# A change to a kernel

A Trainium2 kernel in raw Bass. Each change is traced through the code before it is run; then its result is given, and at the end why.

## The inputs

From the reference program:

~~~python
D_MODEL = 2048
BATCH = 1
SEQ = 1024
DEPTH = 1
CHUNK = 64
N_MEM = 256
EPS = 1e-6
A_HEADS = 16
A_KV_HEADS = 2
A_HEAD_DIM = 64
WINDOW = 128
WINDOW_CHUNKS = WINDOW // CHUNK
A_WIDTH = A_HEADS * A_HEAD_DIM
B_HEADS = 4
B_HEAD_DIM = 128
B_WIDTH = B_HEADS * B_HEAD_DIM
IDX_HEADS = 4
IDX_DIM = 64
TOPK_MAX = 256
Q_BLOCK = 128
C_HEADS = 4
C_HEAD_DIM = 128
C_WIDTH = C_HEADS * C_HEAD_DIM
MIX_WIDTH = A_WIDTH + B_WIDTH + C_WIDTH
N_BUCKETS = 32
MAX_DISTANCE = 1024
N_BIAS_HEADS = A_HEADS + B_HEADS
SPLIT_SIZES = (A_WIDTH, A_KV_HEADS * A_HEAD_DIM, A_KV_HEADS * A_HEAD_DIM,
               B_WIDTH, B_WIDTH, B_WIDTH,
               IDX_HEADS * IDX_DIM, IDX_DIM, IDX_HEADS,
               C_WIDTH, MIX_WIDTH)
IN_WIDTH = sum(SPLIT_SIZES)
kernel_name = "hybrid_chunk_causal_swa_dsa_memory_block"
_drawn_inputs = setup_inputs
def setup_inputs(seed: int = 0) -> dict:
    key = jax.random.key(seed)
    ks = jax.random.split(key, 10)
    f32 = jnp.float32
    x = jax.random.normal(ks[0], (BATCH, SEQ, D_MODEL), f32)
    mem = jax.random.normal(ks[1], (BATCH, N_MEM, D_MODEL), f32)
    g_norm = 1.0 + 0.01 * jax.random.normal(ks[2], (DEPTH, D_MODEL), f32)
    w_in = jax.random.normal(ks[3], (DEPTH, D_MODEL, IN_WIDTH), f32) * D_MODEL ** -0.5
    sinks = jax.random.normal(ks[4], (DEPTH, A_HEADS), f32)
    rel_bias = 0.5 * jax.random.normal(ks[5], (N_BUCKETS, N_BIAS_HEADS), f32)
    g_mem = 1.0 + 0.01 * jax.random.normal(ks[6], (DEPTH, D_MODEL), f32)
    w_mem_kv = jax.random.normal(ks[7], (DEPTH, D_MODEL, 2 * C_WIDTH), f32) * D_MODEL ** -0.5
    w_out = jax.random.normal(ks[8], (DEPTH, MIX_WIDTH, D_MODEL), f32) * MIX_WIDTH ** -0.5
    g_final = 1.0 + 0.01 * jax.random.normal(ks[9], (D_MODEL,), f32)
    return {"x": x, "mem": mem, "g_norm": g_norm, "w_in": w_in, "sinks": sinks,
            "rel_bias": rel_bias, "g_mem": g_mem, "w_mem_kv": w_mem_kv,
            "w_out": w_out, "g_final": g_final}
def setup_inputs(seed=0):
    import zlib
    import numpy as np
    out = dict(_drawn_inputs(seed))
    spreads = {}
    factors = {'g_norm': 8.0, 'sinks': 8.0, 'g_mem': 8.0, 'g_final': 5.571}
    for name, (base, spread) in spreads.items():
        noise = np.random.default_rng([zlib.crc32(name.encode()), seed]).standard_normal(out[name].shape)
        drawn = base * np.exp(spread * noise) if base else spread * noise
        out[name] = __import__('jax').numpy.asarray(drawn.astype(out[name].dtype))
    for name, factor in factors.items():
        out[name] = (out[name] * factor).astype(out[name].dtype)
    return out
~~~

## The kernel

This version passes the check below. Parts that the changes do not touch are left out, as marked.

~~~python
import math
from contextlib import ExitStack
import concourse.bass as bass
from concourse import mybir
F32 = mybir.dt.float32
F32R = mybir.dt.float32r
BF16 = mybir.dt.bfloat16
ALU = mybir.AluOpType
ACT = mybir.ActivationFunctionType
AX = mybir.AxisListType
P = 128
SEQ, D = 1024, 2048
# ... lines 13 to 16 left out
CHUNK = 64
TOPK = 256
ROUNDS = TOPK // 8
# ... lines 20 to 29 left out
C_CQ, C_GATE = 3140, 3652
IKW = 68
MEM_TILES = 8
T_AK, T_AV, T_IQ, T_IK, T_Q0 = 8, 9, 10, 12, 13
T_LOOP = 14
T_B = T_LOOP + 24
T_BHEAD = T_B + 2
# ... lines 37 to 42 stand in the diff
def bucket_edges():
    half, exact = NBUCKET // 2, NBUCKET // 4
    def bucket(rel):
        n = abs(rel)
        if n < exact:
            b = n
        else:
            b = min(half - 1, exact + int(math.log(n / exact) / math.log(MAXDIST / exact) * (half - exact)))
        return b + (half if rel > 0 else 0)
    out, first = [], -(SEQ - 1)
    for rel in range(-(SEQ - 1) + 1, P + 1):
        if rel == P or bucket(rel) != bucket(first):
            out.append((first, rel, bucket(first)))
            first = rel
# ... lines 57 to 59 left out
class Semaphores:
    def __init__(self, sem):
# ... lines 62 to 84 left out
        self.tr_lo = sem("tr_lo")
        self.w_high = sem("w_high")
        self.w_low = sem("w_low")
        self.w_used = sem("w_used")
        self.pg_free = sem("pg_free")
        self.pq_free = sem("pq_free")
        self.stage_ready = sem("stage_ready")
# ... lines 92 to 97 stand in the diff
        self.idx_ready = sem("idx_ready")
        self.relu_ready = sem("relu_ready")
        self.idx_added = sem("idx_added")
        self.isc_done = sem("isc_done")
        self.isc_st0 = sem("isc_st0")
        self.isc_st1 = sem("isc_st1")
        self.mask_done = sem("mask_done")
# ... lines 105 to 108 left out
        self.gate_exp = sem("gate_exp")
# ... lines 110 to 113 left out
        self.memkv_ready = sem("memkv_ready")
# ... lines 115 to 126 left out
        self.y_high = sem("y_high")
        self.y_low = sem("y_low")
# ... lines 129 to 144 left out
def hybrid_layer(nc, x, mem, g_norm, w_in, sinks, rel_bias, g_mem, w_mem_kv, w_out, g_final, out):
    ctx = ExitStack()
    with ctx:
# ... lines 148 to 165 left out
        KB = 1024
# ... lines 167 to 201 left out
        x_raw = at("x_raw", [P, 2, D], F32, R4)
        q0 = at("q0", [P, SEQ], F32, R4)
        gate_last = at("gate_last", [P, SEQ], F32, R4)
        q1 = at("q1", [P, SEQ], F32, R4 + 4 * KB)
        bk1 = at("bk1", [P, SEQ], F32, R4 + 8 * KB)
        ak = at("ak", [P, SEQ], F32, R4 + 12 * KB)
# ... lines 208 to 217 left out
        sg = at("sg", [P, SEQ], F32, R5 + 12 * KB)
        gf_b = at("gf_b", [P, D], F32, R5)
        R6 = take(6 * KB)
        k_hh = [at("k_hh0", [P, SEQ], F32R, R4 + 4 * KB), at("k_hh1", [P, SEQ], F32R, R5)]
        k_ll = [at("k_ll0", [P, SEQ], F32R, R4 + 8 * KB), at("k_ll1", [P, SEQ], F32R, R5 + 4 * KB)]
# ... lines 223 to 249 left out
        masked = at("masked", [CHUNK, CHUNK], F32, take(256))
        assert end[0] <= nc.sbuf_usable_end, (end[0], nc.sbuf_usable_end)
        def pb(name):
            return ctx.enter_context(nc.psum_tensor(name, [P, 2, 512], F32))
        PG, PQ, L, TO = pb("PG"), pb("PQ"), pb("L"), pb("TO")
        PROJ = (PG, PQ)
        T, O = TO[:, 0, :], TO[:, 1, :]
        bank = [t[:, i, :] for t in (PG, PQ, L, TO) for i in range(2)]
        def half_rows(e):
            return slice(CHUNK * e, CHUNK * e + CHUNK)
        ST_K0, ST_IQ, ST_IK, ST_K1 = 2, (4, 6), 8, 10
# ... lines 261 to 267 left out
        def wide(t):
            return t[:, :, :].rearrange("p a b -> p (a b)")
        s = Semaphores(lambda n: ctx.enter_context(nc.semaphore(n)))
        w_loaded = [ctx.enter_context(nc.semaphore(f"w_loaded{i}")) for i in range(4)]
        x_loaded = [ctx.enter_context(nc.semaphore(f"x_loaded{i}")) for i in range(2)]
        xres_loaded = [ctx.enter_context(nc.semaphore(f"xres_loaded{i}")) for i in range(4)]
        y_loaded = [ctx.enter_context(nc.semaphore(f"y_loaded{i}")) for i in range(15)]
        proj_free = (s.pg_free, s.pq_free)
# ... lines 276 to 283 left out
        def _(sp):
            def chunk(n, c, src, k=4, width=P, first=False):
                if not first:
                    sp.wait_ge(s.w_low, n - 3)
                dst = w_raw[:, c, 0:512].rearrange("p (k n) -> p k n", k=k)[:, :, 0:width]
                sp.dma_start(dst, src).then_inc(w_loaded[c], 16)
            def tile(t, view, col, width=P, first=False):
                for c in range(4):
                    chunk(4 * t + c, c, view[c, :, :, bass.ds(col, width)], width=width, first=first)
# ... lines 293 to 295 left out
            sp.dma_start(x_raw[:, 0, :], x_v[0]).then_inc(x_loaded[0], 16)
            sp.dma_start(gx_b[:, :], g_norm[0:1, :].to_broadcast([P, D])).then_inc(s.gx_loaded, 16)
            tile(0, w_mem_v, 0, first=True)
            sp.dma_start(x_raw[:, 1, :], x_v[1]).then_inc(x_loaded[1], 16)
            with sp.Fori(0, NB // 2 - 1) as i:
                for e in range(2):
                    sp.wait_ge(s.turned, 8 + 8 * i + 4 * e + 4)
                    sp.dma_start(x_raw[:, e, :], x_v[2 * i + 2 + e]).then_inc(x_loaded[e], 16)
# ... lines 304 to 306 left out
            sp.wait_ge(s.w_used, 4 * MEM_TILES)
# ... lines 308 to 325 left out
            neg_src = masked[:, :].rearrange("p (o k) -> p o k", o=1).to_broadcast([CHUNK, AH, CHUNK])
            ta_w = ta_dram.rearrange("h p k -> p h k")
            sp.dma_start(ta_w[0:CHUNK, :, 192:256], neg_src).then_inc(s.ta_done, 16)
            sp.dma_start(ta_w[CHUNK:P, :, 0:CHUNK], neg_src).then_inc(s.ta_done, 16)
            tile(T_IK, w_in_v, C_IK, width=IKW)
            tile(T_Q0, w_in_v, C_CQ)
            with sp.Fori(0, 3) as i:
# ... lines 333 to 341 left out
            with sp.Fori(0, 7) as i:
# ... lines 343 to 350 left out
            with sp.Fori(0, 3) as h:
                tile(T_BHEAD + 4 * h, w_in_v, C_GATE + 8 * P + h * P)
                tile(T_BHEAD + 4 * h + 1, w_in_v, C_BQ + P + h * P)
                tile(T_BHEAD + 4 * h + 2, w_in_v, C_BK + P + h * P)
                tile(T_BHEAD + 4 * h + 3, w_in_v, C_BV + P + h * P)
            tile(T_BHEAD + 12, w_in_v, C_GATE + 11 * P)
# ... lines 357 to 365 left out
            def out_chunk(q, m, col):
                chunk(N_OUT + 16 * q + m, m % 4, w_out_v[mix_tile(m), :, bass.ds(col, 512)], k=1, width=512)
            for m in range(16):
# ... lines 369 to 371 left out
                if m < 15:
                    if m % 4 == 0:
                        sp.wait_ge(s.w_used, 4 * T_ALL - 4 + m // 4 + 1)
# ... lines 375 to 390 left out
            with sp.Fori(1, 3) as n:
                out_loads(3 + n, n * 512 - 512, 1)
            for m in range(16):
                if m == 8:
                    load_residual(6, 1024, 1)
                for u in range(2):
                    chunk(N_TAIL + 2 * m + u, (2 * m + u) % 4, w_out_v[mix_tile(m), :, bass.ds(1024 + 512 * u, 512)],
                          k=1, width=512)
            load_residual(7, 1536, 1)
        @block.gpsimd
        def _(pool):
# ... lines 402 to 405 left out
            def low(n, c):
                pool.wait_ge(s.w_high, n + 1)
                pool.tensor_tensor(w_lo[:, c, :], w_raw[:, c, :], w_hi[:, c, :].bitcast(F32), ALU.subtract)\
# ... lines 409 to 411 left out
            with pool.Fori(0, T_LOOP) as t:
                for c in range(4):
                    low(4 * t + c + 3, (c + 3) % 4)
            def normalise(g, b, kind):
                pool.wait_ge(s.recip_ready, g + 1)
                if kind == "A":
# ... lines 418 to 426 left out
            def gated(m, pg_count):
                pool.wait_ge(s.ot_copied, 8 * m + 8)
                pool.wait_ge(s.pg_free, pg_count)
                pool.tensor_tensor(yf[:, :], oT[:, :], sg[:, :], ALU.mult).then_inc(s.yf_ready, 1)
                pool.wait_ge(s.y_free, 32 * m + 32)
                pool.tensor_tensor(yhi_s[:, :], oT[:, :], sg[:, :], ALU.mult).then_inc(s.y_high, 1)
            def y_low(m):
                pool.wait_ge(s.y_high, m + 1)
                pool.tensor_tensor(ylo_s[:, :], yf[:, :], yhi_s[:, :].bitcast(F32), ALU.subtract)\
                    .then_inc(s.y_low, 1)
            def mix(m, kind):
                for slot in range(16):
                    if slot % 2 == 0:
                        low(4 * T_LOOP + 8 * m + slot // 2 + 3, (slot // 2 + 3) % 4)
                    if 0 <= slot - SHIFT[kind] - 1 < NB:
                        b = slot - SHIFT[kind] - 1
                        normalise(8 * m + b, b, kind)
                    if slot == 13:
                        gated(m, m + 8)
                    if slot == 15:
# ... lines 447 to 452 stand in the diff
                low(n + 3, (n + 3) % 4)
            def head(h, pos, last=False):
                m = 12 + h
                for slot in range(24 if last else 32):
                    if slot % 2 == 0 and slot < (8 if last else 32):
                        low(4 * T_BHEAD + 16 * h + slot // 2 + 3, (slot // 2 + 3) % 4)
# ... lines 459 to 467 left out
                else:
                    gated(m, 21 + 2 * h)
                    y_low(m)
            def y_last(half):
# ... lines 472 to 474 left out
                pool.tensor_tensor(yf[:, cols], oT[:, cols], sg[:, cols], ALU.mult).then_inc(s.yf_ready, 1)
                pool.wait_ge(s.y_high, 16 + half)
                pool.tensor_tensor(y_lo[:, 15, cols], yf[:, cols], y_hi[:, 15, cols].bitcast(F32), ALU.subtract)\
                    .then_inc(s.y_low, 1)
            with pool.Fori(0, BH - 1) as h:
# ... lines 480 to 482 left out
            with pool.Fori(N_OUT // 4 + 5, N_TAIL // 4) as t:
                for c in range(4):
                    low(4 * t + c, c)
            for n in range(32):
                pool.wait_ge(s.w_high, N_TAIL + n + 1)
                hi, lo = tail_chunk(n)
                pool.tensor_tensor(lo, w_raw[:, n % 4, :], hi.bitcast(F32), ALU.subtract).then_inc(s.w_low, 1)
# ... lines 490 to 496 left out
        def _(act):
            def norm_root(j, e, raw):
                act.activation(sq_junk[:, :], raw, ACT.Square, accum_out=ssq[:, e:e + 1]).then_inc(s.sq_done, 1)
                act.wait_ge(s.ms_done, j + 1)
                act.activation(rms[:, e:e + 1], ms[:, e:e + 1], ACT.Sqrt).then_inc(s.rt_done, 1)
            def norm_high(j, dst, col):
                for kg in range(4):
                    act.wait_ge(s.turned, 4 * j + kg + 1)
                    act.activation(dst[:, 4 * kg:4 * kg + 4, bass.ds(col, P)],
                                   norm_bank(j, kg).rearrange("p (k t) -> p k t", k=4), ACT.Copy).then_inc(s.tr_hi, 1)
            act.wait_ge(s.mem_loaded0, 16)
            norm_root(0, 0, mem_raw[:, 0, :])
            act.wait_ge(s.mem_loaded1, 16)
            norm_root(1, 1, mem_raw[:, 1, :])
            norm_high(0, memT_hi, 0)
            act.wait_ge(x_loaded[0], 16)
            norm_root(2, 0, x_raw[:, 0, :])
            norm_high(1, memT_hi, P)
            act.wait_ge(x_loaded[1], 16)
            norm_root(3, 1, x_raw[:, 1, :])
            def high(t, c, first=False):
                act.wait_ge(w_loaded[c], 16 * t + 16)
                if not first:
                    act.wait_ge(s.w_used, 4 * t + c - 3)
                act.activation(w_hi[:, c, :], w_raw[:, c, :], ACT.Copy).then_inc(s.w_high, 1)
# ... lines 522 to 524 left out
                else:
                    high(t + 1, c - 1)
            for c in range(4):
                high(0, c, first=True)
            def tile_highs(t, first=0):
                for c in range(first, 4):
                    highs_ahead(t, c)
# ... lines 532 to 542 stand in the diff
                    x_high(i, e)
                    next_highs(i, e)
                    act.wait_ge(s.w_used, 4 * t + 4)
                    act.activation(mk[:, bass.ds(t, 1), :].rearrange("p o n -> p (o n)"), PROJ[e][:, 0, 0:NMEM],
                                   ACT.Copy).then_inc(proj_free[e], 1)
            def mem_value(t):
                act.wait_ge(s.v_turned, t - 3)
                act.activation(mv[:, :, t - 4, :], PROJ[t % 2][:, 0, 0:NMEM].rearrange("p (k d) -> p k d", k=2),
                               ACT.Copy).then_inc(proj_free[t % 2], 1)
            for t in range(4, MEM_TILES):
# ... lines 553 to 555 left out
                next_highs(t // 2, t % 2, root=t < 6)
                act.wait_ge(s.w_used, 4 * t + 4)
                act.activation(mv_stage[:, :], PROJ[t % 2][:, 0, 0:NMEM], ACT.Copy).then_inc(s.stage_ready, 1)
# ... lines 559 to 561 left out
            act.wait_ge(s.w_used, 4 * T_AK + 4)
            act.activation(ak[:, :], wide(PG), ACT.Copy).then_inc(s.pg_free, 1)
            act.wait_ge(s.pg_free, T_AK // 2 + 1)
            def high_twice(dst, src):
                for e in range(2):
                    act.activation(dst[half_rows(e), :], src, ACT.Copy).then_inc(s.stack_high, 1)
            def high_pair(dst, src):
                for e in range(2):
                    act.activation(dst[e][half_rows(e), :], src[half_rows(e), :], ACT.Copy).then_inc(s.stack_high, 1)
            high_twice(k_hh[0], ak[0:CHUNK, :])
            tile_highs(T_AV)
            act.wait_ge(s.w_used, 4 * T_AV + 4)
            act.activation(av_stage[:, :], wide(PQ), ACT.Copy).then_inc(s.stage_ready, 1)
# ... lines 575 to 577 left out
            act.activation(av[:, :, :].rearrange("p k d -> p (k d)"), wide(PQ), ACT.Copy).then_inc(s.pq_free, 1)
            for e in range(2):
                t = T_IQ + e
                tile_highs(t, 2 if e == 0 else 0)
                act.wait_ge(s.w_used, 4 * t + 4)
                high_pair(iq_hl[2 * e:2 * e + 2], wide(PROJ[e]))
            tile_highs(T_IK)
            act.wait_ge(s.w_used, 4 * T_IK + 4)
            high_twice(ik_hh, wide(PG)[0:CHUNK, :])
            act.wait_ge(s.vb_stored, 16)
# ... lines 588 to 594 stand in the diff
                        act.wait_ge(s.idx_added, u - 1)
                    src = wide(L if u % 2 == 0 else TO)
                    act.activation(relu_s[:, u % 2, 0:P * (b + 1)], src[:, 0:P * (b + 1)], ACT.Relu, scale=0.125)\
                       .then_inc(s.relu_ready, 1)
                    if u % 4 == 1 and b > 2:
                        store_scores(act, b - 1)
                if slot % 2 == 0:
                    highs_ahead(T_Q0, slot // 2)
            def gate_exp(m, t):
                act.wait_ge(s.w_used, 4 * t + 4)
                act.activation(sg[:, :], wide(PG), ACT.Exp, scale=-1.0).then_inc(s.gate_exp, 1)
            def probs(g, b, kind):
                act.wait_ge(s.neg_ready, g + 1)
                if kind == "A":
                    k0 = P if b == 0 else 0
                    for e in range(2):
                        v = SA[:, b % 3, e, k0:257]
                        last = act.activation(v, v, ACT.Exp, scale=A_SCALE, bias=neg[:, b, e:e + 1],
                                              accum_out=den[:, b, e:e + 1])
                elif kind == "C":
                    last = act.activation(SA[:, b % 3, 0, 0:NMEM], L[:, b % 2, 0:NMEM], ACT.Exp, scale=BC_SCALE,
                                          bias=neg[:, b, 0:1], accum_out=den[:, b, 0:1])
                else:
                    v = SB[:, b % 2, 0:P * (b + 1)]
                    last = act.activation(v, v, ACT.Exp, scale=BC_SCALE, bias=neg[:, b, 0:1],
                                          accum_out=den[:, b, 0:1])
                last.then_inc(s.probs_ready, 1)
            def turned_probs(g, b, kind):
                act.wait_ge(s.pt_ready, g + 1)
                a, z = (0, 256) if kind == "C" else (256 if b == 0 else 0, 512)
                act.activation((PT if kind == "C" else PT_A)[:, a:z], T[:, a:z], ACT.Copy).then_inc(s.pt_copied, 1)
            def head_out(g, b):
                act.wait_ge(s.ot_ready, g + 1)
                act.activation(oT[:, P * b:P * b + P], O[:, 0:P], ACT.Copy).then_inc(s.ot_copied, 1)
            def y_row(dst, m):
                return dst[bass.ds(m, 1), :, :].rearrange("o p t -> (o p) t").bitcast(F32)
            def y_store(m):
# ... lines 632 to 638 stand in the diff
                else:
                    high_pair(q_hl, wide(PQ))
                o = SHIFT[kind]
                for slot in range(17):
                    if slot == 3 and not first:
                        y_store(m - 1)
                    if slot == 0 and kind == "C":
                        act.activation(mk_now[:, :], mk[:, bass.ds(m, 1), :].rearrange("p o n -> p (o n)"), ACT.Copy)
                        act.activation(mv_now[:, :, :], mv[:, :, bass.ds(m, 1), :].rearrange("p k o d -> p k (o d)"),
                                       ACT.Copy).then_inc(s.memkv_ready, 1)
                    if 0 <= slot - o - 4 < NB:
                        turned_probs(8 * m + slot - o - 4, slot - o - 4, kind)
                    if 0 <= slot - o - 5 < NB:
                        head_out(8 * m + slot - o - 5, slot - o - 5)
                    if slot == 1 and first:
                        store_scores(act, 7)
                        act.wait_ge(s.isc_st0, 48)
# ... lines 656 to 662 stand in the diff
                    if slot % 2 == 0 and slot < 16:
                        c = slot // 2
                        highs_ahead(T_LOOP + 2 * m + c // 4, c % 4)
                    if slot == 8:
                        gate_exp(m, T_LOOP + 2 * m)
# ... lines 668 to 677 stand in the diff
            act.wait_ge(s.w_used, 4 * T_B + 4)
            act.activation(bk0[:, :], wide(PG), ACT.Copy).then_inc(s.pg_free, 1)
            tile_highs(T_B + 1)
            def stage_values(t):
                act.wait_ge(s.w_used, 4 * t + 4)
                act.activation(bv_stage[:, :], wide(PQ), ACT.Copy).then_inc(s.stage_ready, 1)
# ... lines 684 to 687 left out
            def head(h, pos):
# ... lines 689 to 691 left out
                    src = mask_dram[max(0, b - 1), :, P:3 * P] if b == 1 else mask_dram[max(0, b - 1), :, 0:P * (b + 1)]
                    act.dma_start(maskB[:, b % 2, 0:P * (b + 1)], src).then_inc((s.mask_ld0, s.mask_ld1)[b % 2], 16)
                act.wait_ge(s.S_max, 8 * m)
                if h == 0:
                    act.wait_ge(s.tb_built, 16)
                act.dma_start(biasB[:, :], tb_dram[h]).then_inc(s.biasB_loaded, 16)
# ... lines 698 to 703 stand in the diff
                        act.wait_ge(s.v_turned, 6 + h)
                        act.activation((bv0, bv1)[h % 2][:, :, :].rearrange("p k d -> p (k d)"), wide(PQ), ACT.Copy)\
                           .then_inc(s.pq_free, 1)
                    for b in range(NB):
                        two = b >= 4
                        if slot == pos[b] + 4:
                            act.wait_ge(s.bpt_ready, 12 * h + (2 * b - 4 if two else b) + 1)
                            n = P * min(4, b + 1)
                            act.activation(PT[:, 0:n], T[:, 0:n], ACT.Copy).then_inc(s.bpt_copied, 1)
                        if slot == pos[b] + 5 and two:
                            act.wait_ge(s.bpt_ready, 12 * h + 2 * b - 4 + 2)
                            n = P * (b - 3)
                            act.activation(PT[:, 512:512 + n], T[:, 0:n], ACT.Copy).then_inc(s.bpt_copied, 1)
                        if slot == pos[b] + 6:
                            head_out(8 * m + b, b)
                        if slot == pos[b] + 1:
# ... lines 720 to 728 stand in the diff
                    if last and 8 <= slot < 24:
                        k = slot - 8 + 3
                        high(T_ALL + k // 4, k % 4)
                    if slot == 8 and not last:
                        gate_exp(m, T_BHEAD + 4 * h)
                    if last and slot == 15:
                        y_last(0)
                    if slot == 16 and not last:
                        act.wait_ge(s.w_used, 4 * (T_BHEAD + 4 * h + 2))
                        act.activation((q0, q1)[(h + 1) % 2][:, :], wide(PQ), ACT.Copy).then_inc(s.pq_free, 1)
                    if slot == 24 and not last:
                        act.wait_ge(s.w_used, 4 * (T_BHEAD + 4 * h + 3))
                        act.activation((bk0, bk1)[(h + 1) % 2][:, :], wide(PG), ACT.Copy).then_inc(s.pg_free, 1)
                if last:
                    y_last(1)
                else:
                    stage_values(T_BHEAD + 4 * h + 3)
            def y_last(half):
                act.wait_ge(s.yf_ready, 16 + half)
                cols = slice(512 * half, 512 * half + 512)
                act.activation(y_hi[:, 15, cols], yf[:, cols], ACT.Copy).then_inc(s.y_high, 1)
# ... lines 750 to 752 left out
            def root(count, cols):
# ... lines 754 to 762 left out
            def out_n(q, n, first=False, last=False):
                for k in range(3, 16 if last else 19):
                    high(T_ALL + 4 * q + k // 4, k % 4)
                    if k == 7:
                        for j in range(4):
                            square(q - 1, 3 if first else n - 1, j)
                    if k == 8 and first:
                        root(1, slice(0, 4))
                    if k == 12 and first:
                        for j in range(4):
                            store(j + 1, j, j)
            with act.Fori(1, 4) as n:
                out_n(n, n)
            out_n(4, 0, first=True)
            out_n(5, 1, last=True)
            for n in range(32):
                act.wait_ge(w_loaded[n % 4], 16 * (N_TAIL + n - n % 4) // 4 + 16)
                if n % 2 == 0:
                    act.wait_ge(s.w_used, N_TAIL + n // 2 - 3)
                act.activation(tail_chunk(n)[0], w_raw[:, n % 4, :], ACT.Copy).then_inc(s.w_high, 1)
# ... lines 783 to 788 left out
            for j in range(4):
                square(7, 3, j)
                root(2 + j, slice(j, j + 1))
# ... lines 792 to 798 left out
        def _(dve):
# ... lines 800 to 811 left out
            def refine(cols, done):
                dve.wait_ge(s.rstd_done, done + 1)
                dve.tensor_tensor(rfix[:, cols], rstd[:, cols], rstd[:, cols], ALU.mult).then_inc(s.rstd_done, 1)
                dve.wait_ge(s.rstd_done, done + 2)
# ... lines 816 to 818 left out
                dve.wait_ge(s.rstd_done, done + 3)
# ... lines 820 to 822 left out
                dve.wait_ge(s.rstd_done, done + 4)
            def norm_low(j, hi, lo, col):
                for kg in range(4):
                    dve.wait_ge(s.tr_hi, 4 * j + kg + 1)
                    dve.tensor_tensor(lo[:, 4 * kg:4 * kg + 4, bass.ds(col, P)],
                                      norm_bank(j, kg).rearrange("p (k t) -> p k t", k=4),
                                      hi[:, 4 * kg:4 * kg + 4, bass.ds(col, P)].bitcast(F32), ALU.subtract)\
# ... lines 830 to 835 left out
            normed(2, 0, x_raw[:, 0, :], gx_b[:, :])
            norm_low(1, memT_hi, memT_lo, P)
            with dve.Fori(0, 3) as i:
                normed(2 * i + 3, 1, x_raw[:, 1, :], gx_b[:, :])
                norm_low(2 * i + 2, hn_hi, hn_lo, 2 * P * i)
                normed(2 * i + 4, 0, x_raw[:, 0, :], gx_b[:, :])
                norm_low(2 * i + 3, hn_hi, hn_lo, 2 * P * i + P)
            normed(9, 1, x_raw[:, 1, :], gx_b[:, :])
            norm_low(8, hn_hi, hn_lo, 6 * P)
            norm_low(9, hn_hi, hn_lo, 7 * P)
            def low_twice(count, dst, src, high):
                dve.wait_ge(s.stack_high, count)
                for e in range(2):
                    last = dve.tensor_tensor(dst[half_rows(e), :], src, high.bitcast(F32), ALU.subtract)
                    last.then_inc(s.stack_low, 1)
            def low_pair(count, dst, src, free):
                for e in range(2):
                    dve.wait_ge(s.stack_high, count - 1 + e)
                    rows = half_rows(e)
                    last = dve.tensor_tensor(dst[e][half_rows(1 - e), :], src[rows, :], dst[e][rows, :].bitcast(F32),
                                             ALU.subtract)
                    last.then_inc(*((s.stack_low, 1) if e == 0 else (free, 1)))
            low_twice(ST_K0, k_ll[0], ak[0:CHUNK, :], k_hh[0][0:CHUNK, :])
# ... lines 859 to 866 left out
            for first, last, r in bucket_edges():
                for V, rb, heads, zero in ((VA, rbA, AH, 255), (VB, rbB, BH, SEQ - 1)):
                    a, z = max(first + zero, 0), last + zero
# ... lines 870 to 873 left out
            dve.memset(mask_s[CHUNK:P, :], 0.0)
            dve.memset(mask_s[0:CHUNK, 0:64], 0.0)
            dve.memset(mask_s[0:CHUNK, 64:128], MASKED)
            dve.memset(mask_s[0:CHUNK, 128:320], 0.0)
            dve.memset(mask_s[0:CHUNK, 320:384], MASKED)
            dve.memset(mask_s[0:CHUNK, 384:SEQ], 0.0).then_inc(s.mask_done, 1)
            for e in range(2):
                low_pair(ST_IQ[e], iq_hl[2 * e:2 * e + 2], wide(PROJ[e]), proj_free[e])
            low_twice(ST_IK, ik_ll, wide(PG)[0:CHUNK, :], ik_hh[0:CHUNK, :])
            dve.wait_ge(s.iwT_ready, 1)
            dve.memset(pace[:, :], 0.0).then_inc(s.pg_free, 1)
# ... lines 885 to 889 left out
            for u in range(24):
# ... lines 891 to 903 left out
                if h == 3:
# ... lines 905 to 907 left out
                    if b == NB - 1:
                        dve.memset(acc[0:CHUNK, b % 2, w - CHUNK:w - 32], MASKED).then_inc(s.y_free, 32)
                        dve.memset(acc[0:CHUNK, b % 2, w - 32:w], MASKED).then_inc(s.isc_done, 1)
                    else:
                        dve.memset(acc[0:CHUNK, b % 2, w - CHUNK:w], MASKED).then_inc(s.isc_done, 1)
            def choose(pair, n, width):
                if n == 0:
                    dve.wait_ge(s.W_loaded, 16 * pair + 16)
                else:
                    dve.wait_ge(s.top_out, 32 * pair + n)
                carry()
                dve.max(top8[:, :], W[:, 0:width]).then_inc(s.top_max, 1)
                dve.wait_ge(s.top_max, 32 * pair + n + 1)
                carry()
                dve.match_replace(W[:, 0:width], top8[:, :], W[:, 0:width], TAKEN).then_inc(s.top_out, 1)
                if n == ROUNDS - 1:
                    dve.wait_ge(s.top_out, 32 * pair + ROUNDS)
# ... lines 925 to 934 stand in the diff
            def maxima(m, b, kind):
                g = 8 * m + b
                dve.wait_ge(s.logits_ready, g + 1)
                if kind == "C":
                    dve.tensor_reduce(mx[:, b, 0:1], L[:, b % 2, 0:NMEM], AX.X, ALU.max).then_inc(s.S_max, 1)
                    negated(g, b, 1, BC_SCALE)
# ... lines 941 to 954 left out
            def silu(m, part, gate=wide(PG), done=s.pg_free):
                if part == 0:
                    dve.wait_ge(s.gate_exp, m + 1)
                    dve.tensor_scalar(sg[:, :], sg[:, :], 1.0, None, ALU.add).then_inc(s.gate_step, 1)
                elif part < 3:
                    if part == 1:
                        dve.wait_ge(s.gate_step, 3 * m + 1)
                    v = sg[:, 512 * part - 512:512 * part]
                    dve.reciprocal(v, v).then_inc(s.gate_step, 1)
# ... lines 964 to 970 stand in the diff
                    dve.tensor_copy(sink_now[:, :], sinks8[:, bass.ds(2 * (m - 4), 2)]).then_inc(s.sink_ready, 1)
                    dve.wait_ge(s.sink_ready, m - 2)
                for slot in range(16):
                    if 0 <= slot - SHIFT[kind] < NB:
                        maxima(m, slot - SHIFT[kind], kind)
# ... lines 976 to 998 stand in the diff
                for slot in range(32):
                    if slot in pos:
                        b = pos.index(slot)
                        g, w = 8 * m + b, P * (b + 1)
                        dve.wait_ge(s.logits_ready, g + 1)
                        if b == 0:
                            dve.wait_ge(s.biasB_loaded, 16 * h + 16)
                        dve.tensor_tensor(SB[:, b % 2, 0:w], wide(L)[:, 0:w], biasB[:, SEQ - w:SEQ], ALU.add)\
# ... lines 1007 to 1016 left out
                    if 9 <= slot <= 12:
                        if pos is B_POS:
                            silu(m, slot - 9)
                        else:
                            silu(m, slot - 9, gate=gate_last[:, :], done=s.sg_ready)
            with dve.Fori(0, BH - 1) as h:
# ... lines 1023 to 1026 left out
            dve.wait_ge(s.y_low, 17)
            def add_residual(half, n, e, j):
                if j < 3:
                    dve.wait_ge(s.out_done, 12 * half + 3 * n + j + 1)
                else:
                    dve.wait_ge(s.w_used, N_OUT + 64 * half + 16 * n + 16)
# ... lines 1033 to 1045 left out
            def scale(j, cols=slice(0, D)):
                dve.scalar_tensor_tensor(out=h_res[:, j, cols], in0=h_res[:, j, cols], scalar=rstd[:, j:j + 1],
                                         in1=gf_b[:, cols], op0=ALU.mult, op1=ALU.mult).then_inc(s.fin_done, 1)
            with dve.Fori(0, 2) as i:
# ... lines 1050 to 1054 left out
            for j in range(4):
                scale(j)
# ... lines 1057 to 1060 left out
            for j in range(4):
                add_residual(1, 3, 1, j)
                final_root(2 + j, 16 + 12 + j + 1, range(j, j + 1), 44 + 4 * j)
                if j < 3:
                    scale(j)
                else:
                    for i in range(2):
                        scale(j, slice(1024 * i, 1024 * i + 1024))
        @block.tensor
        def _(pe):
            def turn(u, b, srcs, inc):
                for i, src in enumerate(srcs):
# ... lines 1073 to 1083 left out
            def three(dst, hi, lo, rhs_hi, rhs_lo, start, stop):
                for d, r in zip(dst, rhs_hi):
                    pe.matmul(d, hi, r, start=start, stop=False)
                for d, r in zip(dst, rhs_lo):
                    pe.matmul(d, hi, r, start=False, stop=False)
                for d, r in zip(dst, rhs_hi):
                    last = pe.matmul(d, lo, r, start=False, stop=stop)
# ... lines 1091 to 1094 left out
            def mem_tile(t, e, half_t):
                begin(t, e, half_t)
                for c in range(4):
# ... lines 1098 to 1102 left out
                    last.then_inc(s.w_used, 1)
            def slot_of(t, e, half_t, j, width=P):
# ... lines 1105 to 1109 left out
                for k in (2 * j, 2 * j + 1):
                    i = k % 4
                    last = three([PROJ[e][0:width, half, :] for half in range(2)],
                                 w_hi[:, c, P * i:P * i + width], w_lo[:, c, P * i:P * i + width],
                                 [hn_hi[:, k, 512 * half:512 * half + 512] for half in range(2)],
                                 [hn_lo[:, k, 512 * half:512 * half + 512] for half in range(2)], k == 0, k == 15)
                if j % 2 == 1:
                    last.then_inc(s.w_used, 1)
            def turn_values(e, stage, count, n=NB):
                pe.wait_ge(s.stage_ready, count)
                p = wide(PROJ[e])
# ... lines 1121 to 1123 left out
            for t in range(MEM_TILES):
                norm_turn(t + 2, x_raw[:, t % 2, :])
# ... lines 1126 to 1130 left out
                for j in range(8):
                    slot_of(t, t % 2, t // 2, j)
                    if t == T_AK and j == 1:
                        turn_values(1, mv_stage, 4, n=2)
                    if t == T_IQ and j == 1:
                        turn_values(1, av_stage, 5)
            for j in range(8):
# ... lines 1138 to 1150 stand in the diff
                    if u >= 2:
                        pe.wait_ge(s.relu_ready, u - 1)
                    dst = wide(L if u % 2 == 0 else TO)
                    for a in range(0, P * (b + 1), 512):
                        z = max(min(a + 512, P * (b + 1)), a + 256)
                        for part, keys in enumerate((ik_hh, ik_ll)):
                            last = pe.matmul(dst[:, a:z], iq_hl[h][:, P * b:P * b + P], keys[:, a:z],
                                             start=part == 0, stop=part == 1)
                    last.then_inc(s.idx_ready, 1)
            def logits(m, b, kind, group):
                if kind == "C":
                    if b == 0:
                        pe.wait_ge(s.pq_free, m + 7)
                        pe.wait_ge(s.memkv_ready, m + 1)
# ... lines 1165 to 1167 left out
                else:
# ... lines 1169 to 1174 left out
                    for e in range(2):
                        for part, keys in enumerate((k_hh, k_ll)):
# ... lines 1177 to 1179 left out
            def turn_probs(m, b, kind):
                pe.wait_ge(s.norm_ready, 8 * m + b + 1)
                for kt in range(1 if kind == "A" and b == 0 else 0, 2):
                    for e in range(2 if kind == "A" else 1):
                        i = 2 * kt + e if kind == "A" else kt
                        last = pe.transpose(T[:, P * i:P * i + P], SA[:, b % 3, e, P * kt:P * kt + P], ident[:, :])
                last.then_inc(s.pt_ready, 1)
            def weigh(m, b, kind, group):
# ... lines 1188 to 1193 left out
                else:
                    kts = (1,) if b == 0 else (0, 1)
                    for e in range(2):
                        for kt in kts:
                            i = 2 * kt + e
                            last = pe.matmul(O[CHUNK * e:CHUNK * e + CHUNK, 0:P],
                                             av[:, b - 1 + kt, CHUNK * group:CHUNK * group + CHUNK],
                                             PT_A[:, P * i:P * i + P], start=kt == kts[0], stop=kt == 1)
                last.then_inc(s.ot_ready, 1)
            def mix(m, kind, group):
                for slot in range(16):
                    t = T_LOOP + 2 * m + slot // 8
                    slot_of(t, slot // 8, m + 7, slot % 8)
                    b = slot - SHIFT[kind]
                    if 0 <= b - 4 < NB:
                        weigh(m, b - 4, kind, group)
                    if 0 <= b - 3 < NB:
                        turn_probs(m, b - 3, kind)
                    if 0 <= b < NB:
# ... lines 1213 to 1221 stand in the diff
                for j in range(8):
                    slot_of(t, t % 2, t // 2, j)
            def out_step(q, e, half, k):
                if half == 0 and q == 0:
                    if k < 15:
                        pe.wait_ge(y_loaded[k], 32)
                    else:
                        pe.wait_ge(s.y_low, 16)
# ... lines 1230 to 1239 left out
                last.then_inc(s.w_used, 1)
            def head(h, pos):
                m = 12 + h
                q, bk, bv = (q0, q1)[h % 2], (bk0, bk1)[h % 2], (bv0, bv1)[h % 2]
                for slot in range(24 if h == BH - 1 else 32):
                    if h < BH - 1 or slot < 8:
                        t = T_BHEAD + 4 * h + slot // 8
# ... lines 1247 to 1271 left out
                    if slot in pos:
                        b = pos.index(slot)
                        if b == 0:
                            pe.wait_ge(s.pq_free, 19 if h == 0 else 19 + 2 * h)
                            pe.wait_ge(s.pg_free, 20 + 2 * h)
                        else:
                            pe.wait_ge(s.S_biased, 8 * h + b)
                        for a in range(0, P * (b + 1), 512):
                            z = min(a + 512, P * (b + 1))
                            last = pe.matmul(wide(L)[:, a:z], q[:, P * b:P * b + P], bk[:, a:z], start=True, stop=True)
                        last.then_inc(s.logits_ready, 1)
                    if h == BH - 1 and slot >= 8:
                        if slot == 8:
                            pe.wait_ge(s.pg_free, 27)
# ... lines 1286 to 1297 left out
            pe.wait_ge(s.y_low, 17)
# ... lines 1299 to 1301 left out
            for j in range(4):
# ... lines 1303 to 1308 left out
                last.then_inc(*((s.out_done, 1) if j < 3 else (s.w_used, 16)))
_INS = ["x", "mem", "g_norm", "w_in", "sinks", "rel_bias", "g_mem", "w_mem_kv", "w_out", "g_final"]
_OUTS = [((1, SEQ, D), "float32")]
def kernel(**inputs):
# ... lines 1313 to 1322 left out
    for i, (shape, dtype) in enumerate(_OUTS):
# ... lines 1324 to 1329 left out
~~~

## The check

Each version is built for the chip and then run in the instruction-level simulator with its race detector on. The run must end, and the outputs must be finite and agree with the reference within bounds. A version can fail by a data race, a semaphore race, a deadlock, NaN or inf, wrong values, a read of memory that it has not written, or a refusal by the build. The simulator fills memory that was never written with NaN and refuses most reads of bytes that still belong to an earlier tile.

## Change 1, to the kernel above

~~~diff
--- before.py
+++ after.py
@@ -37,6 +37,7 @@
 T_ALL = T_BHEAD + 13
 N_OUT = 4 * T_ALL
 N_TAIL = N_OUT + 96
+UNITS_AT = (0, 4, 4, 4, 3, 3, 3, 3)
 B_POS = [0, 3, 6, 10, 14, 18, 22, 26]
 SHIFT = {"C": 0, "A": 1}
 B_LAST = [0, 2, 4, 6, 9, 12, 15, 18]
@@ -92,6 +93,7 @@
         self.v_turned = sem("v_turned")
         self.stack_high = sem("stack_high")
         self.stack_low = sem("stack_low")
+        self.k1_low = sem("k1_low")
         self.iwT_ready = sem("iwT_ready")
         self.iw_turned = sem("iw_turned")
         self.iw_ready = sem("iw_ready")
@@ -447,6 +449,11 @@
                         y_low(m)
             with pool.Fori(0, 4) as m:
                 mix(m, "C")
+            pool.wait_ge(s.stack_high, ST_K1)
+            for e in range(2):
+                last = pool.tensor_tensor(k_ll[1][half_rows(e), :], ak[CHUNK:P, :],
+                                          k_hh[1][CHUNK:P, :].bitcast(F32), ALU.subtract)
+                last.then_inc(s.k1_low, 1)
             with pool.Fori(4, 12) as m:
                 mix(m, "A")
             for n in range(4 * T_B, 4 * T_BHEAD):
@@ -532,11 +539,11 @@
             def x_high(i, e):
                 norm_high(2 * i + 2 + e, hn_hi, 2 * P * i + P * e)
             def next_highs(i, e, root=True):
+                if root:
+                    act.wait_ge(x_loaded[e], 16 * i + 32)
+                    norm_root(2 * i + e + 4, e, x_raw[:, e, :])
                 for c in range(4):
                     high(2 * i + e + 1, c)
-                    if c == 2 and root:
-                        act.wait_ge(x_loaded[e], 16 * i + 32)
-                        norm_root(2 * i + e + 4, e, x_raw[:, e, :])
             with act.Fori(0, 2) as i:
                 for e in range(2):
                     t = 2 * i + e
@@ -588,7 +595,7 @@
             act.activation(iwT[CHUNK:IKW, :], wide(PG)[CHUNK:IKW, :], ACT.Copy).then_inc(s.iwT_ready, 1)
             act.wait_ge(s.iw_turned, 1)
             for slot in range(8):
-                for u in range(3 * slot, 3 * slot + 3):
+                for u in range(sum(UNITS_AT[:slot]), sum(UNITS_AT[:slot + 1])):
                     b = 2 + u // 4
                     act.wait_ge(s.idx_ready, u + 1)
                     if u >= 2:
@@ -632,7 +639,7 @@
                 act.wait_ge(s.y_low, m + 1)
                 act.dma_start(y_row(yhi_dram, m), yhi_s[:, :].bitcast(F32)).then_inc(s.y_free, 16)
                 act.dma_start(y_row(ylo_dram, m), ylo_s[:, :].bitcast(F32)).then_inc(s.y_free, 16)
-            def mix(m, kind, pair=None, width=0, first=False):
+            def mix(m, kind, pair=None, width=0, first=False, scores_slot=1):
                 act.wait_ge(s.w_used, 4 * (T_LOOP + 2 * m))
                 if kind == "C":
                     act.activation(q0[:, :], wide(PQ), ACT.Copy).then_inc(s.pq_free, 1)
@@ -656,7 +663,7 @@
                         act.wait_ge(s.isc_st1, 48)
                     if 0 <= slot - o - 1 < NB:
                         probs(8 * m + slot - o - 1, slot - o - 1, kind)
-                    if slot == 1 and pair is not None:
+                    if slot == scores_slot and pair is not None:
                         act.wait_ge(s.mask_done, pair + 1)
                         act.dma_start(mask_dram[pair, :, 0:width], mask_s[:, 0:width]).then_inc(s.mask_stored, 16)
                         act.dma_start(W[:, 0:width], isc_dram[pair, :, 0:width]).then_inc(s.W_loaded, 16)
@@ -668,10 +675,13 @@
             for m in range(4):
                 mix(m, "C", pair=m // 2 if m % 2 == 0 else None, width=512, first=m == 0)
             high_twice(k_hh[1], ak[CHUNK:P, :])
-            for lo, width in ((2, 768), (4, 1024)):
-                with act.Fori(lo, lo + 2) as pair:
-                    mix(2 * pair, "A", pair, width)
-                    mix(2 * pair + 1, "A")
+            with act.Fori(2, 4) as pair:
+                mix(2 * pair, "A", pair, 768)
+                mix(2 * pair + 1, "A")
+            mix(8, "A", 4, 1024)
+            mix(9, "A")
+            mix(10, "A", 5, 1024, scores_slot=5)
+            mix(11, "A")
             act.wait_ge(s.w_used, 4 * T_B)
             act.activation(q0[:, :], wide(PQ), ACT.Copy).then_inc(s.pq_free, 1)
             tile_highs(T_B)
@@ -698,6 +708,11 @@
                 load_mask(0)
                 load_mask(1)
                 for slot in range(25 if last else 33):
+                    if last and slot == 8:
+                        act.wait_ge(s.w_used, 4 * (T_BHEAD + 4 * h + 1))
+                        act.activation(gate_last[:, :], wide(PG), ACT.Copy).then_inc(s.pg_free, 1)
+                        act.wait_ge(s.pg_free, 27)
+                        act.activation(sg[:, :], gate_last[:, :], ACT.Exp, scale=-1.0).then_inc(s.gate_exp, 1)
                     if slot == 3:
                         y_store(m - 1)
                     if slot == 2:
@@ -720,9 +735,6 @@
                             probs(8 * m + b, b, "B")
                             if b + 2 < NB:
                                 load_mask(b + 2)
-                    if last and slot == 8:
-                        gate_exp(m, T_BHEAD + 4 * h)
-                        act.activation(gate_last[:, :], wide(PG), ACT.Copy).then_inc(s.pg_free, 1)
                     if slot % 2 == 0 and slot < (8 if last else 32):
                         c = slot // 2
                         highs_ahead(T_BHEAD + 4 * h + c // 4, c % 4)
@@ -925,10 +937,17 @@
                     dve.wait_ge(s.mask_stored, 16 * pair + 16)
                     dve.tensor_scalar(mask_s[:, 0:width], W[:, 0:width], BELOW_MASKED, MASKED, ALU.is_gt, ALU.mult)\
                        .then_inc(s.mask_done, 1)
-            ROUNDS_AT = ([0, 0, 1, 1, 2, 1, 2, 1, 1] + [0] * 3 + [1, 1, 1, 2],
-                         [1, 1, 1, 2, 1, 2, 1, 2, 1] + [0] * 3 + [1, 1, 2, 2])
-            assert sum(ROUNDS_AT[0]) + sum(ROUNDS_AT[1]) == ROUNDS
-            LAST_ROUNDS_AT = ([0, 0] + [1] * 7 + [0] * 3 + [1] * 4, [1] * 9 + [0] * 3 + [1] * 4)
+            def schedule(counts, pair, done, width):
+                return [[(pair, done + sum(counts[:slot]) + i, width) for i in range(c)] for slot, c in enumerate(counts)]
+            FIRST = [0, 0, 1, 1, 2, 1, 2, 1, 1] + [0] * 3 + [1, 1, 1, 2]
+            SECOND = [1, 1, 1, 2, 1, 2, 1, 2, 1] + [0] * 2 + [1, 1, 2, 1, 1]
+            assert sum(FIRST + SECOND) == ROUNDS
+            TILE8 = [0, 0, 1, 1, 1, 1, 2, 1, 1] + [0] * 3 + [1, 1, 1, 2]
+            TILE9 = [1, 1, 1, 1, 1, 2, 1, 1, 1] + [0] * 3 + [1, 1, 1, 2]
+            TILE10 = [1, 1, 1, 1] + [0] * 12
+            TILE10_LATE = [0] * 7 + [1, 1] + [0] * 3 + [1] * 4
+            TILE11 = [1] * 9 + [0] * 3 + [1] * 4
+            assert sum(TILE8 + TILE9 + TILE10) == ROUNDS
             def negated(g, b, n, scale):
                 dve.wait_ge(s.S_max, g + 1)
                 dve.tensor_scalar(neg[:, b, 0:n], mx[:, b, 0:n], -scale, None, ALU.mult).then_inc(s.neg_ready, 1)
@@ -964,7 +983,7 @@
                 else:
                     dve.wait_ge(s.gate_step, 3 * m + 3)
                     dve.tensor_tensor(sg[:, :], gate, sg[:, :], ALU.mult).then_inc(done, 1)
-            def mix(m, kind, pair, second, width, rounds=ROUNDS_AT):
+            def mix(m, kind, rounds):
                 if kind == "A":
                     low_pair(ST_K1 + 2 * (m - 4) + 2, q_hl, wide(PQ), s.pq_free)
                     dve.wait_ge(s.S_max, 8 * m)
@@ -976,23 +995,22 @@
                     if 0 <= slot - SHIFT[kind] - 1 < NB:
                         b = slot - SHIFT[kind] - 1
                         reciprocals(8 * m + b, b, 2 if kind == "A" else 1)
-                    for n in range(rounds[second][slot]):
-                        choose(pair, second * sum(rounds[0]) + sum(rounds[second][:slot]) + n, width)
+                    for pair, n, width in rounds[slot]:
+                        choose(pair, n, width)
                     if 9 <= slot <= 12:
                         silu(m, slot - 9)
             for kind, lo, width in (("C", 0, 512), ("A", 2, 768)):
                 if lo == 2:
                     dve.wait_ge(s.sink_ready, 1)
-                    dve.wait_ge(s.memkv_ready, 4)
-                    low_twice(ST_K1, k_ll[1], ak[CHUNK:P, :], k_hh[1][CHUNK:P, :])
                 with dve.Fori(lo, lo + 2) as pair:
-                    mix(2 * pair, kind, pair, False, width)
-                    mix(2 * pair + 1, kind, pair, True, width)
-            for second in range(2):
-                mix(8 + second, "A", 4, second, 7 * P)
-            for second in range(2):
-                mix(10 + second, "A", 5, second, 8 * P, LAST_ROUNDS_AT)
-            for n in range(sum(LAST_ROUNDS_AT[0]) + sum(LAST_ROUNDS_AT[1]), ROUNDS):
+                    mix(2 * pair, kind, schedule(FIRST, pair, 0, width))
+                    mix(2 * pair + 1, kind, schedule(SECOND, pair, sum(FIRST), width))
+            mix(8, "A", schedule(TILE8, 4, 0, 7 * P))
+            mix(9, "A", schedule(TILE9, 4, sum(TILE8), 7 * P))
+            both = zip(schedule(TILE10, 4, sum(TILE8 + TILE9), 7 * P), schedule(TILE10_LATE, 5, 0, 8 * P))
+            mix(10, "A", [a + b for a, b in both])
+            mix(11, "A", schedule(TILE11, 5, sum(TILE10_LATE), 8 * P))
+            for n in range(sum(TILE10_LATE + TILE11), ROUNDS):
                 choose(5, n, 8 * P)
             def head(h, pos):
                 m = 12 + h
@@ -1138,13 +1156,13 @@
                 slot_of(T_IK, 0, T_IK // 2, j, width=P)
             for j in range(8):
                 slot_of(T_Q0, 1, T_Q0 // 2, j)
-                if j == 0:
+                if j == 1:
                     pe.wait_ge(s.pg_free, T_IK // 2 + 1)
                     for b in range(NB):
                         last = pe.transpose(T[:, 4 * b:4 * b + 4], iwT[CHUNK:IKW, P * b:P * b + P], ident[CHUNK:IKW, CHUNK:IKW])
                     last.then_inc(s.iw_turned, 1)
                     pe.wait_ge(s.stack_low, 6)
-                for u in range(3 * j, 3 * j + 3):
+                for u in range(sum(UNITS_AT[:j]), sum(UNITS_AT[:j + 1])):
                     b, h = 2 + u // 4, u % 4
                     if u == 1:
                         pe.wait_ge(s.iw_ready, 1)
@@ -1213,9 +1231,9 @@
                         logits(m, b, kind, group)
             with pe.Fori(0, 4) as m:
                 mix(m, "C", 0)
-            pe.wait_ge(s.stack_low, 8)
             with pe.Fori(4, 8) as m:
                 mix(m, "A", 0)
+            pe.wait_ge(s.k1_low, 2)
             with pe.Fori(8, 12) as m:
                 mix(m, "A", 1)
             for t in (T_B, T_B + 1):
~~~

### Trace

1. Hunks in order.
- a. New `UNITS_AT`, sum 0+4+4+4+3+3+3+3 = 24.
- b. New semaphore `k1_low`.
- c. Pool: waits `stack_high >= ST_K1` (10), writes `k_ll[1]` (F32R, R5+4 KB) from `ak` and `k_hh[1]`, increments `k1_low` twice.
- d. ACT `next_highs`: `norm_root` moves before the four `high` calls.
- e. ACT index loop takes units by `UNITS_AT`.
- f. ACT `mix`: `scores_slot` places the `mask_dram` store and the `W` load.
- g. ACT: tiles 8 to 11 unrolled, tile 10 with `scores_slot=5`.
- h, i. ACT last head, slot 8: copy PG to `gate_last`, wait `pg_free >= 27`, Exp from `gate_last` to `sg`, moved to the top of the slot.
- j, k. DVE: new round schedules for `choose`.
- l. DVE: `low_twice(ST_K1, ...)` and the `memkv_ready >= 4` wait removed; pair 4 finishes in tile 10.
- m, n. PE: `iwT` transposes at j == 1; units by `UNITS_AT`.
- o. PE: `stack_low >= 8` removed; `k1_low >= 2` before m = 8.

2. `stack_low` count. DVE increments: `low_twice(ST_K0)` gives 2, two iq `low_pair` give 3 and 4, `low_twice(ST_IK)` gives 5 and 6. This matches `pe.wait_ge(s.stack_low, 6)`. The removed `low_twice(ST_K1)` gave 7 and 8. Each A tile's `low_pair` then adds one to `stack_low` (e = 0) and one to `pq_free` (e = 1). Before the change the count after tile m was 8+(m-3); now it is 6+(m-3), ending at 14 instead of 16. Does any wait need the old values? The only printed one was the removed `>= 8`. The A branch of `logits` (lines 1169 to 1174) is left out. By analogy with the C branch it can wait on `pq_free >= m+7`, which the e = 1 subtraction increments. No printed wait starves.

3. Operand legality of hunk c. All three operands are SBUF. Both inputs start at partition 64; the output starts at 0 for e = 0 and 64 for e = 1. Pool already writes `w_lo` by the same subtraction, but there input and output partitions coincide. The Trainium skill, "GPSIMD Engine Reference", states that core k owns partitions 16k to 16k+15 for ordinary compute, and that for `tensor_tensor` each core works on its native partitions. For e = 0 the read is at 64..127 and the write at 0..63. Whether the build refuses that shift, the Trainium skill does not say. The refusal it does record concerns two inputs with different starts, and these are equal. This stays a possible H, not a shown one.

4. Reads of hunk c. `stack_high`: k0 gives 2, iq gives 4 and 6, ik gives 8, and `high_twice(k_hh[1], ...)` gives 9 and 10. So `>= 10` follows both ACT writes of `k_hh[1]`. `ak` was written before `act.wait_ge(s.pg_free, T_AK // 2 + 1)` on ACT, so it is covered through the same chain. Is there a cycle? ACT's `high_twice` follows its C mixes, which need only pool's C mixes. ACT's `mix(4)` comes later, so there is none.

5. Write of `k_ll[1]` at R5+4 KB..8 KB. What lived there before? The allocations at lines 208 to 217 are left out. The removed `memkv_ready >= 4` suggests `mk`/`mv` share R5 and are last read by ACT's copies in `mix(3)` slot 0. Pool's wait is on completion of later ACT instructions. The completion of `high_twice` follows those copies on ACT's strict FIFO queue. The ordering holds as far as ACT's in-order queue is accepted. The reader is PE group 1, behind `k1_low >= 2`, the final count. `ak` at R4+12 KB is not overlaid by any printed name during the A tiles.

6. Removed PE wait. PE's `mix(4..7)` uses `k_hh[0]` and `k_ll[0]`, covered by `stack_low >= 6`, since all increments come from DVE in order. The `q_hl` wait is in left-out lines.

7. Hunk d. `norm_root(j = t+4)` needs `x_loaded[e] >= 16i+32`, issued after `turned >= 8+8i+4e+4`, that is the turn of j = t+2. The preceding `x_high(i, e)` already waited on that turn. It then waits `ms_done >= j+1` from DVE's `normed(j)`. DVE order for t = 0: `normed(3)`, `norm_low(2)`, `normed(4)`. `norm_low(2)` needs `tr_hi`, given by `x_high` just before. PE's `mem_tile(t)` needs highs of tile t, issued one trip earlier. The last root, t = 5, is j = 9, after `norm_low(7)`. No cycle, and the `ssq`/`rms` column e sees the same predecessors.

8. Index units. Slots take u = none, 0-3, 4-7, 8-11, 12-14, 15-17, 18-20, 21-23 on both engines. PE j needs highs of `T_Q0`; ACT issues `highs_ahead` at slots 0, 2, 4, 6 after that slot's units. PE's `slot_of(j)` for chunk j//2 needs a high issued three chunks ahead, so ACT slot 0 now runs unblocked. Transposes into T at j = 1 precede u = 0, and u = 1 (writing TO) still waits `iw_ready`. ACT waits `iw_turned >= 1` before slot 0, so PE's j = 0 and 1 must not need slot 0. They use chunk 0, whose high came from `tile_highs(T_IK)`. No stall.

9. Round schedules. FIRST = 9+5 = 14; SECOND = 12+6 = 18, 16 entries; total 32. TILE8 = 8+5 = 13, TILE9 = 10+5 = 15, TILE10 = 4; total 32. TILE10_LATE = 6 with 16 entries, TILE11 = 13, and the tail runs n = 19..31. Indices are contiguous per pair, so the `top_out` and `top_max` counts 32·pair+n hold.

10. Deadlock in tile 10? DVE finishes pair 4 at slot 3 and increments `mask_done` to 6. ACT at slot 5 waits `mask_done >= pair+1` = 6 (memset 1, pairs 0..4). DVE slots 0..3 need logits b ≤ 2 and probs b ≤ 1, which ACT issues by slot 3. ACT loads `W`, and DVE waits `W_loaded >= 96` at slot 7. ACT's slots up to 5 need `neg_ready` for b ≤ 3 (DVE slot 4) and `pt_ready` for b = 0, needing reciprocals at DVE slot 2. The `W` overwrite follows the mask computation that read it. In tile 8, DVE starts pair 4 at slot 2 after ACT's load at slot 1, as before. No cycle.

11. Hunks h and i. `gate_exp` waited `4t+4`, equal to `4*(T_BHEAD+4h+1)`. The `pg_free` count: head h = 3 starts at 26 (`20+2h`), and the copy makes 27, which PE also waits for. So the wait orders the `gate_last` write before the Exp read. `gate_last` overlays `q0`; head 3 uses `q1`, and `S_max >= 8m` closes head 2's reads. The `sg` write must follow pool's `gated(14)`. `y_store(14)` at slot 3 waited `y_low >= 15`, which follows it. Moving the block to the top of slot 8 needs PE's slot 7 projection, which depends only on ACT work of earlier slots.

12. Weighing. No printed line shows a certain fault. The riskiest new access is pool's write of `k_ll[1]`, closed by `pool.wait_ge(s.stack_high, ST_K1)` and `pe.wait_ge(s.k1_low, 2)`. The remaining risks are the partition-shifted Pool operand of step 3 and an unseen `stack_low` wait. The forecast is a pass.

Verdict before the run: it passes the check (chance of passing: 62 in 100).

### Result

The version failed with a data race.

~~~text
RaceCondition: Serialization hazard (Pool instruction with Q7 core 4 reading SBUF partitions 64-79 then Pool instruction with Q7 core 0 reading SBUF partitions 64-79): the earlier instruction is Pool instruction #142 and engine Pool is only synchronized with Pool instructions through #140 when the current instruction issues; two Q7 cores both reading, or both writing, the same 16 SBUF partitions at the same time can corrupt data and hang the Pool engine (seen on trn2 hardware). Make the Pool engine wait for the earlier instruction's completion before it issues the current one.
Earlier instruction:
I-1276 :  PL TensorTensor wait:S[y_high]>=R[Pool_tmp_1273] out=[dt.float32r@ylo_s_76_set:[[1024, 128], [1, 1024]]] in=[dt.float32@yf_74_set:[[1024, 128], [1, 1024]], dt.float32@yhi_s_75_set:[[1024, 128], [1, 1024]]] op=AluOpType.subtract  update:S[y_low]++1
Current instruction:
I-1280 :  PL TensorTensor wait:S[stack_high]>=10 out=[dt.float32r@k_ll1_100_set:[[1024, 64], [1, 1024]]] in=[dt.float32@ak_85_set+65536:[[1024, 64], [1, 1024]], dt.float32@k_hh1_98_set+65536:[[1024, 64], [1, 1024]]] op=AluOpType.subtract  update:S[k1_low]++1
~~~

## Trying a fix

The message names two Pool subtractions. #142 is `y_low(3)`, from the last trip of the C loop, over 128 partitions: its core 4 reads partitions 64-79. The current one, e = 0 of the added block, reads `ak[CHUNK:P, :]`; cores are counted from that start partition, so core 0 reads 64-79. Its only wait, `stack_high >= 10`, is on ACT; Pool's own knowledge ends at #140, likely the `yhi_s` write behind `y_high`. The added block lacks a wait for `y_low >= 4`. The same slip follows it: e = 1 reads and writes 64-79 with core 0, and the next 128-partition `low` of `mix(4)` uses core 4. A wait for `k1_low >= 2` is due there. The two subtractions share one core mapping on their inputs. Waits at the block's borders keep the work on Pool.

~~~diff
--- before.py
+++ after.py
@@ -450,4 +450,5 @@
             with pool.Fori(0, 4) as m:
                 mix(m, "C")
+            pool.wait_ge(s.y_low, 4)
             pool.wait_ge(s.stack_high, ST_K1)
             for e in range(2):
@@ -455,4 +456,5 @@
                                           k_hh[1][CHUNK:P, :].bitcast(F32), ALU.subtract)
                 last.then_inc(s.k1_low, 1)
+            pool.wait_ge(s.k1_low, 2)
             with pool.Fori(4, 12) as m:
                 mix(m, "A")
~~~

The C tiles raise `y_low` four times, so 4 is complete with #142; `k1_low` reaches 2 with e = 1. Both counts come from earlier Pool instructions, so neither wait can close a cycle, and no count or space changes. Between e = 0 and e = 1 each input block keeps its core, and the outputs lie on different partitions. What remains is a second fault hidden behind this one, chiefly in left-out waits on `stack_low` or the new DVE schedule. Chance of passing: 82 in 100.

The patched version passed the check.

The pass confirms that the block's two borders are ordered, and that e = 0 and e = 1 need no wait between them in this check; the patched version was not run on a chip. The patch cures the fault. It gives up Pool's overlap of `y_low(3)` with e = 0, and of e = 1 with the next `low`. No run tested either wait alone, so the need for `k1_low >= 2` rests on the core rule.

## Why change 1 failed

The rule comes from the message: two Q7 cores must not both read, or both write, one 16-partition group at the same time. It reports the harm as seen on trn2 hardware. The Trainium skill, "GPSIMD Engine Reference", states that consecutive Pool instructions are no barrier between the cores. Before the change DVE did this subtraction in `low_twice`, so no Q7 core took part in it.

The trace in hindsight. Step 3 saw the shift, "For e = 0 the read is at 64..127 and the write at 0..63", but tested it only as a refusal: "This stays a possible H". The patched version keeps the shift and builds, so that risk was not real. Step 3's fixed map, core k on partitions 16k to 16k+15, is false for an operand that starts at partition 64, since the cores are counted from the operand's start partition.

Steps 4 and 5 checked the new instructions against ACT and PE. No step visited their Pool neighbours: `y_low(m)` at `slot == 15` before them and `low` after them. The page cited in step 3 warns that Pool cores run ahead into the next instruction.

Step 9's counts hold. Step 12 was wrong that no printed line shows a certain fault: it named the right instruction, but its write of `k_ll[1]` where the reported race is on its reads, and neither wait that it called closing orders that instruction after `y_low(3)`.

To carry over. When an operation moves onto Pool, compare the start partitions of its operands with those of the Pool instructions before and after it. Where different starts give one 16-partition group to two different cores, and both instructions read it or both write it, the later one must be ordered after the completion of the earlier one. A wait on the earlier one's completion semaphore does this. A wait on another engine's semaphore does it only where that increment itself follows the earlier one's completion.
